# A change to a kernel

A Trainium2 kernel in Tile. Each change is traced through the code before it is run; then its result is given, and at the end why.

## The inputs

From the reference program:

~~~python
D_MODEL = 2048
BATCH = 1
SEQ = 256
DEPTH = 1
H_A = 8
KV_A = 2
HPG_A = H_A // KV_A
HD_A = 128
L_CMP = 32
STRIDE_CMP = 16
L_SEL = 64
N_SEL = 8
WIN_A = 512
H_B = 8
KV_B = 2
HPG_B = H_B // KV_B
HD_B = 64
WIN_B = 128
H_C = 4
HD_C = 128
BLK_C = 256
TOPK_C = 3
Q_BLOCK = 128
GATHER_CHUNK = 64
N_GROUPS = 4
EXP_PER_GROUP = 8
N_EXPERTS = N_GROUPS * EXP_PER_GROUP
D_EXPERT = 256
TOPK_EXPERT = 2
LN_EPS = 1e-5
NEG_INF = -1e30
Q_A_W = H_A * HD_A
KV_A_W = 3 * 2 * KV_A * HD_A
GATE_A_W = 3 * H_A
Q_B_W = H_B * HD_B
KV_B_W = KV_B * HD_B
C_W = H_C * HD_C
MERGE_W = 3 * D_MODEL
IN_WIDTHS = (Q_A_W, KV_A_W, GATE_A_W, Q_B_W, KV_B_W, KV_B_W, C_W, C_W, C_W, MERGE_W)
D_IN = sum(IN_WIDTHS)
kernel_name = 'hybrid_nsa_swa_moba_hmoe'
~~~

The reference program's inputs, by name, type and shape:

~~~text
x: float32 [1, 256, 2048]
w_in: float32 [1, 2048, 11032]
nsa_cmp_pos: float32 [1, 2, 32, 128]
nsa_cmp_w: float32 [1, 2, 32, 128, 128]
sink_b: float32 [1, 8]
w_br_a: float32 [1, 1024, 2048]
w_br_b: float32 [1, 512, 2048]
w_br_c: float32 [1, 512, 2048]
w_out: float32 [1, 2048, 2048]
ln1_g: float32 [1, 2048]
ln1_b: float32 [1, 2048]
w_group: float32 [1, 2048, 4]
b_group: float32 [1, 4]
w_router: float32 [1, 2048, 32]
b_router: float32 [1, 32]
w_gate: float32 [1, 32, 2048, 256]
w_up: float32 [1, 32, 2048, 256]
w_down: float32 [1, 32, 256, 2048]
ln2_g: float32 [1, 2048]
ln2_b: float32 [1, 2048]
~~~

## The kernel

This version passes the check below. Parts that the changes do not touch are left out, as marked.

~~~python
import math
from contextlib import ExitStack
import concourse.bass as bass
import concourse.tile as tile
from concourse import mybir
from concourse.masks import make_identity
from concourse._compat import with_exitstack
F32 = mybir.dt.float32
F32R = mybir.dt.float32r
I32 = mybir.dt.int32
AF = mybir.ActivationFunctionType
ALU = mybir.AluOpType
AX = mybir.AxisListType
PSUM = bass.MemoryType.PSUM
P = 128
T = 256
NB = 2
D = 2048
KD = D // P
# ... lines 20 to 22 left out
BIG = 1.0e30
EPS = 1e-5
ALPHA = 2.0 ** 0.25
NE = 32
DE = 256
CAP = 32
NQ = NE // 4
MAX_EXT = 15
IF_AT = 5
KC = 8
LAST = ((0, 512), (512, 512), (1024, 512), (1536, 256), (1792, 256))
V_SLC, V_WIN, V_B, V_C, V_G = 0, 256, 512, 640, 1152
@with_exitstack
def hybrid_layer(ctx, tc, ins, out, taps=None):
    nc = tc.nc
    ve, sc, pe, gp = nc.vector, nc.scalar, nc.tensor, nc.gpsimd
# ... lines 39 to 41 left out
    cst = ctx.enter_context(tc.tile_pool(name="cst", bufs=1, side="left"))
    ident = cst.tile([P, P], F32, name="ident")
    make_identity(nc, ident)
    def const(shape, nm, dt=F32):
        return cst.tile([P, *shape], dt, name=nm)
    def iota(alloc, nm, shape, pattern, base, mult):
        t = alloc(shape, nm)
        gp.iota(t, pattern=pattern, base=base, channel_multiplier=mult, allow_small_or_imprecise_dtypes=True)
# ... lines 50 to 62 left out
    psb = psb_stack.enter_context(tc.tile_pool(name="psb", bufs=1, space=PSUM, reuse_waits="tile"))
# ... lines 64 to 66 left out
    zp = z_stack.enter_context(tc.tile_pool(name="zp", bufs=1, side="right", reuse_waits="tile"))
    def psum_mm(name):
        return psa.tile([P, 512], F32, tag="mm", bufs=4, name=name)
    def split(hi, lo, src):
        sc.copy(out=hi, in_=src)
        ve.tensor_tensor(out=lo, in0=src, in1=hi.bitcast(F32), op=ALU.subtract)
    def load_chunk(src, shape, name):
        raw = w_pool.tile([P, *shape], F32, tag="raw", bufs=3, name=f"raw_{name}")
        nc.sync.dma_start(out=raw, in_=src)
# ... lines 76 to 79 left out
    def split_chunk(src, a, b, name, parts=1):
        raw = load_chunk(src, [a, b], name)
        wh, wl = halves(a, b, name)
        for i in range(0, a, a // parts):
            c = slice(i, i + a // parts)
# ... lines 85 to 98 left out
    for i, tag in ((2, "oh"), (3, "ol")):
        pair = o_pool.tile([P, 2, KD, P], F32R, tag=tag, name=f"z{i}hl")
        zfirst.append((pair[:, 0], pair[:, 1]))
    def load_x(k0, k1, cuts=1):
        raw = xg.tile([P, k1 - k0, T], F32, tag="gm", bufs=6, name=f"raw_x{k0}")
        n = (k1 - k0) // cuts
        for c in range(cuts):
            def part(c=c):
                s, d = slice(k0 + c * n, k0 + c * n + n), slice(c * n, c * n + n)
                nc.sync.dma_start(out=raw[:, d, :], in_=ins["xT"][:, s, :])
                split(xh[:, s, :], xl[:, s, :], raw[:, d, :])
            yield part
    def load_z(blocks, k0, k1):
        n = k1 - k0
        raw = w_pool.tile([P, len(blocks), n, P], F32, tag="raw", bufs=3, name=f"raw_z{blocks[0]}_{k0}")
        for j, i in enumerate(blocks):
            def part(j=j, i=i):
                nc.sync.dma_start(out=raw[:, j], in_=ins["wz"][i][:, k0:k1])
                for q in range(0, n, 4):
                    c = slice(k0 + q, k0 + q + 4)
# ... lines 119 to 134 left out
    nc.sync.dma_start(out=pos_sb, in_=ins["pos"])
    sink_bc = zp.tile([P, 8], F32, name="sink_bc")
    nc.sync.dma_start(out=sink_bc, in_=ins["sink"].partition_broadcast(P))
    dist = zp.tile([P, 2, P], F32, name="dist")
    gp.iota(dist, pattern=[[-P, 2], [-1, P]], base=P, channel_multiplier=1, allow_small_or_imprecise_dtypes=True)
    mask = zp.tile([P, 2, P], F32, name="mask")
    gp.memset(mask, 0.0)
    gp.affine_select(out=mask[:, 0, :], in_=mask[:, 0, :], pattern=[[1, P]], compare_op=ALU.is_gt,
                     fill=-BIG, base=0, channel_multiplier=-1)
    gp.affine_select(out=mask[:, 1, :], in_=mask[:, 1, :], pattern=[[-1, P]], compare_op=ALU.is_ge,
                     fill=-BIG, base=0, channel_multiplier=1)
# ... lines 146 to 148 left out
    gp.iota(distc, pattern=[[P, 2], [-16, 15]], base=-31, channel_multiplier=1, allow_small_or_imprecise_dtypes=True)
    ve.tensor_scalar(out=okc, in0=distc, scalar1=0.0, scalar2=None, op0=ALU.is_ge)
    ve.tensor_scalar(out=maskc, in0=okc, scalar1=1.0, scalar2=BIG, op0=ALU.subtract, op1=ALU.mult)
    sel_k = zp.tile([P, 30], F32, name="sel_k")
    sel_v = zp.tile([P, 2, 4, 32], F32, name="sel_v")
    gp.memset(sel_k, 0.0)
    gp.memset(sel_v, 0.0)
    for par in range(2):
        gp.affine_select(out=sel_k, in_=sel_k, pattern=[[-1, 30]], compare_op=ALU.not_equal, fill=1.0,
                         base=-32 * par, channel_multiplier=1)
        for g in range(2):
            gp.affine_select(out=sel_v[:, g], in_=sel_v[:, g], pattern=[[0, 4], [-1, 32]], compare_op=ALU.not_equal,
                             fill=1.0, base=-(64 + 32 * par + 15 * g), channel_multiplier=1)
# ... lines 162 to 164 left out
    def project(dst, scale=1.0):
# ... lines 166 to 169 left out
        else:
            wh, wl = split_chunk(ins["wz"][i], KD, P, f"z{i}", 4 if i < NF + 2 else 1)
# ... lines 172 to 175 left out
        sc.activation(out=part, in_=ps[:, T:2 * T], func=AF.Copy, scale=scale)
        ve.scalar_tensor_tensor(out=dst, in0=ps[:, :T], scalar=scale, in1=part, op0=ALU.mult, op1=ALU.add)
    def zt(nm, nblk, tag=None, bufs=1):
# ... lines 179 to 181 left out
    gp.memset(cin_all[:, :, :, 30:32], 0.0)
    for kv in range(2):
# ... lines 184 to 186 left out
        src = cin_all[:, kv]
        for g in range(2):
            win = t[:, g, :].rearrange("p (n l) -> p l n", l=16)
            for h in range(2):
                ve.tensor_tensor(
                    out=src[:, 16 * h:16 * h + 16, 15 * g:15 * g + 15], in0=win[:, :, h:h + 15],
                    in1=pos_sb[:, kv, 16 * h:16 * h + 16].unsqueeze(2).to_broadcast([P, 16, 15]), op=ALU.add)
        cin.append(src)
    psc = psb.tile([P, 512], F32, tag="o", bufs=1, name="pscmp")
    def cmp_chunk(c):
        raw = load_chunk(ins["cmpw"][c], [2, 8, P], f"cw{c}")
# ... lines 198 to 228 left out
    ve.tensor_copy(out=csum, in_=psc[:, 0:P])
# ... lines 230 to 235 left out
    ve.tensor_copy(out=kcmp.rearrange("p g n -> p (g n)"), in_=psk[:, 0:30])
    ve.tensor_copy(out=vcmp.rearrange("p g d -> p (g d)"), in_=psk[:, P:3 * P])
    vs = zp.tile([P, NB, NVT * NV], F32, tag="vs", name="vs")
    def project_tok(evac, src, ncol, name, ah=xh, al=xl, k0=0, nk=KD, cuts=1, parts=1):
        w = ncol // cuts
        pss = [[psum_mm(f"ps{name}_{tb}_{h}")[:, 0:w] for tb in range(NB)] for h in range(cuts)]
        for c in range(nk // 4):
            wh, wl = split_chunk(src[c], 4, ncol, f"{name}_{c}", parts)
            for h in range(cuts):
                cols = slice(h * w, h * w + w)
                for tb in range(NB):
                    t = slice(tb * P, tb * P + P)
                    for k4 in range(4):
                        k = k0 + 4 * c + k4
                        for j, (a, b) in enumerate(((ah, wh), (ah, wl), (al, wh))):
# ... lines 251 to 255 left out
    for n in range(NVT):
        project_tok(lambda tb, p_: sc.copy(out=vs[:, tb, n * NV:(n + 1) * NV], in_=p_), ins["wv"][n], NV, f"v{n}")
    ge = zp.tile([P, NB, 8, 3], F32, name="ge")
    glog = vs[:, :, V_G:V_G + 24].rearrange("p b (h c) -> p b h c", c=3)
    ve.tensor_scalar(out=ge, in0=glog, scalar1=-80.0, scalar2=None, op0=ALU.max)
    sc.activation(out=ge, in_=ge, func=AF.Exp, scale=-1.0)
    ve.tensor_scalar(out=ge, in0=ge, scalar1=1.0, scalar2=None, op0=ALU.add)
# ... lines 263 to 266 left out
    def after(first, ins_, why):
        tc.add_manual_dep(ins_.ins, first.ins.name,
                          mybir.DependencyInfo(mybir.DependencyClass.NoSync, mybir.DependencyReason.DATA), reason=why)
    def later(fn):
        pending.append(fn)
    def run_pending(tr):
        fns = pending[:]
        pending.clear()
        for fn in fns:
            first = fn()
            if tr is not None:
                after(tr, first, "output products go behind the next transposes")
# ... lines 279 to 284 left out
    def attn_probs(name, ps, bias, bias0, sink=None, gate=None):
        s = zp.tile([P, 3 * P], F32, tag="sprob", bufs=3, name=f"s_{name}")
        st = zp.tile([P, 8], F32, tag="sstat", bufs=4, name=f"st_{name}")
        init = -3.0e38 if sink is None else sink
        ve.tensor_tensor_reduce(out=s[:, 0:P], in0=ps[:, 0:P], in1=bias0, scale=1.0, scalar=init,
                                op0=ALU.add, op1=ALU.max, accum_out=st[:, 0:1])
        ve.tensor_tensor_reduce(out=s[:, P:3 * P], in0=ps[:, P:3 * P], in1=bias, scale=1.0, scalar=init,
                                op0=ALU.add, op1=ALU.max, accum_out=st[:, 1:2])
        ve.tensor_scalar(out=st[:, 2:4], in0=st[:, 0:2], scalar1=-1.0, scalar2=None, op0=ALU.mult)
        sc.activation(out=s[:, 0:P], in_=s[:, 0:P], func=AF.Exp, bias=st[:, 2:3], accum_out=st[:, 4:5])
        last_exp[0] = sc.activation(out=s[:, P:3 * P], in_=s[:, P:3 * P], func=AF.Exp, bias=st[:, 3:4],
                                    accum_out=st[:, 5:6])
        if sink is not None:
            last_exp[0] = sc.activation(out=st[:, 6:8], in_=st[:, 2:4], func=AF.Exp, bias=sink)
            ve.tensor_tensor(out=st[:, 4:6], in0=st[:, 4:6], in1=st[:, 6:8], op=ALU.add)
        if gate is not None:
            ve.tensor_tensor(out=st[:, 4:6], in0=st[:, 4:6], in1=gate, op=ALU.mult)
        ve.reciprocal(out=st[:, 4:6], in_=st[:, 4:6])
        ve.tensor_scalar(out=s[:, 0:P], in0=s[:, 0:P], scalar1=st[:, 4:5], scalar2=None, op0=ALU.mult)
        ve.tensor_scalar(out=s[:, P:3 * P], in0=s[:, P:3 * P], scalar1=st[:, 5:6], scalar2=None, op0=ALU.mult)
        pt = psb.tile([P, 512], F32, tag="t", bufs=1, name=f"pt_{name}")
        for j in range(3):
            tr = pe.transpose(pt[:, j * P:(j + 1) * P], s[:, j * P:(j + 1) * P], ident)
        pT = zp.tile([P, 3 * P], F32, tag="pT", bufs=3, name=f"pT_{name}")
        sc.copy(out=pT, in_=pt[:, 0:3 * P])
        run_pending(tr)
        return pT
    def attn_out(po, pT, v0, v1, start, stop):
        first = pe.matmul(po[:, 0:2 * P], v0, pT[:, 0:2 * P], start=start, stop=False)
        pe.matmul(po[:, P:2 * P], v1, pT[:, 2 * P:3 * P], start=False, stop=stop)
        return first
    def evac_o(po, p0, p1, chunk):
        sc.copy(out=oh_[p0:p1, chunk, :], in_=po[p0:p1, :T])
        ve.tensor_tensor(out=ol_[p0:p1, chunk, :], in0=po[p0:p1, :T],
                         in1=oh_[p0:p1, chunk, :].bitcast(F32), op=ALU.subtract)
    def cmp_probs(i, q):
        g = i // 4
        ps = psb.tile([P, 512], F32, tag="s", bufs=2, name=f"psc{i}")
        pv = ps[:, 0:30].rearrange("p (b n) -> p b n", b=2)
        for tb in range(NB):
# ... lines 325 to 327 left out
        ve.scalar_tensor_tensor(out=s, in0=distc, scalar=-(2.0 ** -(i + 1)), in1=pv, op0=ALU.mult, op1=ALU.add)
        ve.tensor_tensor(out=s, in0=s, in1=maskc, op=ALU.add)
        ve.tensor_reduce(out=mx, in_=s, axis=AX.X, op=ALU.max)
        ve.tensor_tensor(out=s, in0=s, in1=mx.unsqueeze(2).to_broadcast([P, 2, 15]), op=ALU.subtract)
        last_exp[0] = sc.activation(out=s, in_=s, func=AF.Exp)
        ve.tensor_reduce(out=mx, in_=s, axis=AX.X, op=ALU.add)
        ve.tensor_tensor(out=mx, in0=mx, in1=ge[:, :, i, 0], op=ALU.mult)
        ve.reciprocal(out=mx, in_=mx)
        ve.tensor_tensor(out=s, in0=s, in1=okc, op=ALU.mult)
        ve.tensor_tensor(out=s, in0=s, in1=mx.unsqueeze(2).to_broadcast([P, 2, 15]), op=ALU.mult)
        pt = psb.tile([P, 512], F32, tag="t", bufs=1, name=f"ptc{i}")
        for tb in range(NB):
            tr = pe.transpose(pt[0:15, tb * P:(tb + 1) * P], s[:, tb, :], ident)
        cT = zp.tile([P, T], F32, tag="cT", bufs=2, name=f"cT{i}")
        sc.copy(out=cT[0:15, :], in_=pt[0:15, 0:T])
        run_pending(tr)
        return cT
    for i in range(8):
# ... lines 346 to 357 left out
        bias = zp.tile([P, 2, P], F32, tag="bias", bufs=2, name=f"bias{i}")
        ve.scalar_tensor_tensor(out=bias[:, 1, :], in0=dist[:, 1, :], scalar=-slope, in1=mask[:, 1, :],
                                op0=ALU.mult, op1=ALU.add)
        ve.tensor_scalar(out=bias[:, 0, :], in0=dist[:, 0, :], scalar1=-slope, scalar2=None, op0=ALU.mult)
        bf = bias.rearrange("p a b -> p (a b)")
        b0 = bias[:, 1, :]
# ... lines 364 to 369 left out
        for br, (kt, vo) in enumerate(((kslc, V_SLC), (kwin, V_WIN))):
            nm = f"a{br}_{i}"
            pT = attn_probs(nm, *attn_scores((nm, qa[:, 0], kt[:, g])), bf, b0, gate=ge[:, :, i, br + 1])
            def branch_out(i=i, br=br, pT=pT, c0=vo + g * P, po=po):
                first = attn_out(po[0], pT, vs[:, 0, c0:c0 + P], vs[:, 1, c0:c0 + P], False, br == 1)
                if br == 1:
                    evac_o(po[0], 0, P, i)
                return first
            later(branch_out)
        if i < 4:
            both = []
            for h, gb_ in ((i, 0), (i + 4, 64)):
                both.append((f"b{h}", qbs[i][gb_:gb_ + 64], kb[gb_:gb_ + 64, 0]))
            pTs = []
            for h, ps in zip((i, i + 4), attn_scores(*both)):
                biasw = zp.tile([P, 2, P], F32, tag="biasw", bufs=2, name=f"biasw{h}")
                ve.scalar_tensor_tensor(out=biasw, in0=dist, scalar=-(2.0 ** -(h + 1)), in1=mask, op0=ALU.mult, op1=ALU.add)
                pTs.append(attn_probs(f"b{h}", ps, biasw.rearrange("p a b -> p (a b)"), b0 if h == i else biasw[:, 1, :],
                                      sink=sink_bc[:, h:h + 1]))
            def b_out(i=i, pTs=pTs):
                po = psb.tile([P, 512], F32, tag="o", bufs=1, name=f"pob{i}")
                first = None
                for c, n, blk, p in ((0, 2 * P, 0, 0), (P, P, 1, 2 * P)):
                    for j, pT in enumerate(pTs):
                        c0 = V_B + 64 * j
                        op = pe.matmul(po[64 * j:64 * j + 64, c:c + n], vs[:, blk, c0:c0 + 64], pT[:, p:p + n],
                                       start=(blk == 0), stop=(blk == 1))
                        first = first or op
                evac_o(po, 0, P, 8 + i)
                return first
            later(b_out)
        if i % 2 == 1:
            pT = attn_probs(f"c{i}", *attn_scores((f"c{i}", qm[:, 0], km[:, 0])), bf, b0)
            def c_out(i=i, c=i // 2, pT=pT):
                po = psb.tile([P, 512], F32, tag="o", bufs=1, name=f"poc{i}")
                c0 = V_C + c * P
                first = attn_out(po, pT, vs[:, 0, c0:c0 + P], vs[:, 1, c0:c0 + P], True, True)
                evac_o(po, 0, P, 12 + c)
                return first
# ... lines 409 to 415 left out
    gp.memset(ones, 1.0)
    ln1 = const([512], "ln1")
    gp.memset(ln1, 0.0)
    for j, nm in enumerate(("ln1_g", "ln1_b")):
        nc.sync.dma_start(out=ln1[4 * j:4 * j + 4, :], in_=ins[nm].rearrange("o (n f) -> (o n) f", n=4))
    nc.sync.dma_start(out=rbias, in_=ins["br"].partition_broadcast(P))
    nc.sync.dma_start(out=g1T, in_=ins["ln1_gT"])
    nc.sync.dma_start(out=b1T, in_=ins["ln1_bT"])
    psc_stack = ExitStack()
    psc = psc_stack.enter_context(tc.tile_pool(name="psc", bufs=1, space=PSUM, reuse_waits="tile"))
    mp = phase_a.enter_context(tc.tile_pool(name="mp", bufs=1, side="right", reuse_waits="tile"))
# ... lines 427 to 430 left out
    nc.sync.dma_start(out=wrg, in_=ins["wr"])
    gm = {}
    def gate_tile(n, b):
        i = 3 * n + b
        t = xg.tile([P, NB, 512], F32, tag="gm", bufs=6, name=f"gm{i}")
        project_tok(lambda tb, p_: sc.copy(out=t[:, tb, :], in_=p_), ins["wg"][i], 512, f"g{i}")
# ... lines 437 to 442 left out
    ve.tensor_tensor(out=rtmp, in0=wrg, in1=b1T.unsqueeze(2).to_broadcast([P, KD, 36]), op=ALU.mult)
    ve.tensor_reduce(out=rsum[:, 0, :], in_=rtmp.rearrange("p k c -> p c k"), axis=AX.X, op=ALU.add)
    ve.tensor_tensor(out=wrg, in0=wrg, in1=g1T.unsqueeze(2).to_broadcast([P, KD, 36]), op=ALU.mult)
    ve.tensor_reduce(out=rsum[:, 1, :], in_=wrg.rearrange("p k c -> p c k"), axis=AX.X, op=ALU.add)
    prs = psc.tile([P, 512], F32, tag="tr", bufs=2, name="prs")
    pe.matmul(prs[:, 0:72], ones, rsum.rearrange("p a c -> p (a c)"), start=True, stop=True)
    ve.tensor_tensor(out=rbias, in0=rbias, in1=prs[:, 0:36], op=ALU.add)
    ve.tensor_scalar(out=rsum[:, 1, :], in0=prs[:, 36:72], scalar1=1.0 / D, scalar2=None, op0=ALU.mult)
    ve.tensor_tensor(out=wrg, in0=wrg, in1=rsum[:, 1:2, :].to_broadcast([P, KD, 36]), op=ALU.subtract)
    for n in range(4):
        for b, (k0, nk) in enumerate(((0, 8), (8, 4), (12, 4))):
            g = gm[n, b]
            sg = sc.activation(out=g, in_=g, func=AF.Sigmoid)
            tc.add_manual_dep(sg.ins, last_exp[0].ins.name,
                              mybir.DependencyInfo(mybir.DependencyClass.NoSync, mybir.DependencyReason.DATA),
                              reason="one table switch")
            def merge(tb, p_):
                ve.tensor_tensor(out=g[:, tb], in0=g[:, tb], in1=p_, op=ALU.mult)
                if b:
                    ve.tensor_tensor(out=gm[n, 0][:, tb], in0=gm[n, 0][:, tb], in1=g[:, tb], op=ALU.add)
            project_tok(merge, ins["wbr"][n][k0 // 4:], 512, f"b{n}{b}", oh_, ol_, k0, nk)
        for tb in range(NB):
            pt = psc.tile([P, 4, P], F32, tag="tr", bufs=2, name=f"psm{n}{tb}")
            for d in range(4):
                pe.transpose(pt[:, d, :], gm[n, 0][:, tb, d * P:(d + 1) * P], ident)
            t = slice(tb * P, tb * P + P)
            split(mh[:, 4 * n:4 * n + 4, t], ml[:, 4 * n:4 * n + 4, t], pt)
# ... lines 470 to 474 left out
    r = e1.tile([P, NB, D], F32, name="res")
# ... lines 476 to 478 left out
    gp.memset(eps, EPS)
    pl = [psc.tile([P, 36], F32, tag=f"lg{tb}", bufs=1, name=f"pl{tb}") for tb in range(NB)]
    for n in range(4):
        xt = mp.tile([P, NB, 512], F32, tag="xt", bufs=2, name=f"xt{n}")
        nc.sync.dma_start(out=xt, in_=ins["x"][:, :, n * 512:(n + 1) * 512].rearrange("b p f -> p b f"))
        cuts = 2 if n == 3 else 1
        w = 512 // cuts
        def residual(tb, p_, h=0):
            cs = slice(n * 512 + h * w, n * 512 + h * w + w)
            ve.scalar_tensor_tensor(out=r[:, tb, cs], in0=xt[:, tb, h * w:h * w + w], scalar=ALPHA, in1=p_, op0=ALU.mult, op1=ALU.add)
            ve.bn_stats(out=st1[:, tb, n + h, :], in_=r[:, tb, cs])
        project_tok(residual, ins["wo"][n], 512, f"o{n}", mh, ml, cuts=cuts)
        if n == 2:
            sc.activation(out=warm, in_=st1[:, 0, 2, 1:2], func=AF.Sqrt, scale=0.0, bias=eps)
        rT = mp.tile([P, NB, 4, P], F32, tag="rT", bufs=1, name=f"rT{n}")
        for h in range(cuts):
            dd = range(h * 4 // cuts, (h + 1) * 4 // cuts)
            for tb in range(NB):
                pt = psc.tile([P, 4, P], F32, tag="tr", bufs=2, name=f"psr{n}{tb}{h}")
                for d in dd:
                    pe.transpose(pt[:, d, :], r[:, tb, n * 512 + d * P:n * 512 + (d + 1) * P], ident)
                (ve.tensor_copy if tb and n == 3 else sc.copy)(out=rT[:, tb, dd[0]:dd[-1] + 1], in_=pt[:, dd[0]:dd[-1] + 1])
            for tb in range(NB):
                for d in dd:
                    k = 4 * n + d
                    pe.matmul(pl[tb], rT[:, tb, d, :], wrg[:, k, :], start=(k == 0), stop=(k == KD - 1))
    phase_a.close()
    psc_stack.close()
    psa_stack.close()
    def sb_pool(nm, side):
        return ctx.enter_context(tc.tile_pool(name=nm, bufs=1, side=side, reuse_waits="tile"))
    rgl = sb_pool("rgl", "left")
    xep = sb_pool("xep", "left")
    rga = sb_pool("rga", "right")
    rgw = [sb_pool(f"rgw{i}", "right") for i in range(3)]
    xp = sb_pool("xp", "right")
    rp = sb_pool("rp", "right")
# ... lines 516 to 531 stand in the diff
        return ws
    def load_d(qd, c):
        w = ring(f"wd{qd}_{c}")
        nc.sync.dma_start(out=w, in_=ins["wd"][qd, c].rearrange("p e f d -> p (e f d)"))
        return w.rearrange("p (e f d) -> p e f d", e=4, f=2)
    def load_last(h):
        w = ring(f"wdl{h}")[:, 0:2048]
# ... lines 539 to 548 stand in the diff
        mv = const([NB, 2], f"mv{nm}")
        rs = const([NB, 2], f"rs{nm}")
        for tb in range(NB):
            ve.bn_aggr(out=mv[:, tb, :], in_=st[:, tb, :, :])
        sc.activation(out=rs[:, :, 0], in_=mv[:, :, 1], func=AF.Sqrt, bias=eps)
        ve.reciprocal(out=rs[:, :, 0], in_=rs[:, :, 0])
        return mv, rs
    pad(rp, 320, "pad_e")
    mv1, rs1 = norm_stats(st1, "1")
    ve.scalar_tensor_tensor(out=rs1[:, :, 1], in0=mv1[:, :, 0], scalar=-1.0, in1=rs1[:, :, 0], op0=ALU.mult, op1=ALU.mult)
    rev = iota(small, "rev", [8], [[-1, 8]], 8, 0)
    lg = small([NB, 36], "lg")
    for tb in range(NB):
        ve.scalar_tensor_tensor(out=lg[:, tb, :], in0=pl[tb], scalar=rs1[:, tb, 0:1], in1=rbias, op0=ALU.mult, op1=ALU.add)
    gl_, el = lg[:, :, 0:4], lg[:, :, 4:36].rearrange("p b (g e) -> p b g e", g=4)
    def rev_bc(n, shape):
        t = rev[:, 8 - n:8]
        for _ in range(len(shape) - 2):
            t = t.unsqueeze(1)
        return t.to_broadcast(shape)
    class FirstMax:
        def __init__(self, src, nm):
            self.src, self.shape = src, list(src.shape)
            self.m = small(self.shape[1:-1] + [1], f"m_{nm}")
            self.k = small(self.shape[1:], f"k_{nm}")
            self.km = small(self.shape[1:-1] + [1], f"km_{nm}")
        def steps(self):
            n = self.shape[-1]
            return [
                lambda: ve.tensor_reduce(out=self.m, in_=self.src, axis=AX.X, op=ALU.max),
                lambda: ve.tensor_tensor(out=self.k, in0=self.src, in1=self.m.to_broadcast(self.shape), op=ALU.is_equal),
                lambda: ve.tensor_tensor(out=self.k, in0=self.k, in1=rev_bc(n, self.shape), op=ALU.mult),
                lambda: ve.tensor_reduce(out=self.km, in_=self.k, axis=AX.X, op=ALU.max),
                lambda: ve.tensor_tensor(out=self.k, in0=self.k, in1=self.km.to_broadcast(self.shape), op=ALU.is_equal),
            ]
    el2 = small([NB, 4, 8], "el2")
    f1, f2, fg = FirstMax(el, "e1"), FirstMax(el2, "e2"), FirstMax(gl_, "g")
    for a_, b_ in zip(f1.steps(), fg.steps()):
        a_()
        b_()
    ve.scalar_tensor_tensor(out=el2, in0=f1.k, scalar=-2.0 * BIG, in1=el, op0=ALU.mult, op1=ALU.add)
    for a_ in f2.steps():
        a_()
    gb = fg.k.unsqueeze(3).to_broadcast([P, NB, 4, 8])
    asg = small([NB, 4, 8], "asg")
    ve.tensor_tensor(out=asg, in0=f1.k, in1=f2.k, op=ALU.add)
    ve.tensor_tensor(out=asg, in0=asg, in1=gb, op=ALU.mult)
    rows = {}
    filler = [None]
    def row_pair(n, behind=None):
        for j in range(2):
            ps = rows[n, j] = psm.tile([P, 512], F32, tag=("sc", "dn")[j], bufs=2, name=f"ln1_{n}{j}")
            for h in (0, 256):
                filler[0] = op = pe.matmul(ps[:, h:h + 256], ident[:, 4 * j + n:4 * j + n + 1].to_broadcast([P, P]), ln1[:, h:h + 256],
                          start=True, stop=True)
                if behind is not None:
                    after(behind, op, "rows wait for the first experts")
    row_pair(0)
    row_pair(1)
    tri = rp.tile([P, 2, P], F32, tag="hT", bufs=1, name="tri")[:, 0, :]
    gp.affine_select(out=tri, in_=ones, pattern=[[1, P]], compare_op=ALU.is_gt, fill=0.0, base=0, channel_multiplier=-1)
    iot = iota(small, "iot", [P], [[1, P]], 1, 0)
    af = asg.rearrange("p b g e -> p b (g e)")
    pp = psm.tile([P, 3, NE], F32, tag="sm", bufs=1, name="pp")
    pp_op = pe.matmul(pp[:, 0, :], tri, af[:, 0, :], start=True, stop=True)
    after(filler[0], pp_op, "rows fill the wait for the routing")
    pe.matmul(pp[:, 1, :], ones, af[:, 0, :], start=True, stop=False)
    pe.matmul(pp[:, 1, :], tri, af[:, 1, :], start=False, stop=True)
    posm = small([NB, NE], "posm")
    ve.scalar_tensor_tensor(out=posm, in0=pp[:, 0:2, :], scalar=1.0, in1=af, op0=ALU.add, op1=ALU.mult)
    def slots_of(G, cw, nm):
        ps = psm.tile([P, 512], F32, tag="sm", bufs=1, name=f"psl{nm}")
        n = cw.shape[-1]
        for tb in range(NB):
# ... lines 623 to 645 stand in the diff
    def back_onehot(ps, parts, token_col, nm):
        wsl = rp.tile([P, 2], F32, tag="wsl", bufs=2, name=f"wsl{nm}")
        GT = xp.tile([P, T], F32, tag="GT", bufs=1, name=f"GT{nm}")
        for (p0, p1, col) in parts:
            ve.tensor_copy(out=wsl[p0:p1, 0:1], in_=ps[p0:p1, col:col + 1])
        ve.tensor_copy(out=wsl[:, 1:2], in_=ps[:, token_col:token_col + 1])
        for tb in range(NB):
            ve.tensor_scalar(out=GT[:, tb * P:(tb + 1) * P], in0=iot, scalar1=float(tb * P), scalar2=wsl[:, 1:2],
                             op0=ALU.add, op1=ALU.is_equal)
        return wsl, GT
    def gather(G, xe, c, nm):
        ps = psm.tile([P, 512], F32, tag="xt", bufs=2, name=f"psx{nm}{c}")[:, 0:2 * P].rearrange("p (a b) -> p a b", a=2)
        for kk in range(2):
            k = 2 * c + kk
            for tb in range(NB):
                pe.matmul(ps[:, kk, :], x1[:, tb, k * P:(k + 1) * P], G[:, tb, :], start=(tb == 0), stop=(tb == 1))
        for kk in range(2):
            k = 2 * c + kk
            if c % 2 == 0:
                sc.activation(out=xe[:, k, :], in_=ps[:, kk, :], func=AF.Identity, scale=g1T[:, k:k + 1], bias=b1T[:, k:k + 1])
            else:
                ve.tensor_scalar(out=xe[:, k, :], in0=ps[:, kk, :], scalar1=g1T[:, k:k + 1], scalar2=b1T[:, k:k + 1],
                                 op0=ALU.mult, op1=ALU.add)
    def onehots(qd):
        G = xp.tile([P, NB, P], F32, tag="G", bufs=1, name=f"G{qd}")
        op = ve.tensor_tensor(
            out=G.rearrange("p b (e s) -> p b e s", e=4),
            in0=iot[:, 0:CAP].unsqueeze(1).unsqueeze(1).to_broadcast([P, NB, 4, CAP]),
# ... lines 674 to 696 stand in the diff
        for f in range(2):
            for e in range(4):
                op = pe.matmul(ps[e * CAP:(e + 1) * CAP, :], hT[:, f, e * CAP:(e + 1) * CAP], wdn[:, e, f, :],
                               start=(f == 0), stop=(f == 1), tile_position=(0, e * CAP))
        return ps, op
    G0, g0_op = onehots(0)
    x1 = xp.tile([P, NB, D], F32, name="x1")
    for n in range(4):
        c = slice(n * 512, n * 512 + 512)
        for tb in range(NB):
            sc.activation(out=x1[:, tb, c], in_=r[:, tb, c], func=AF.Identity, scale=rs1[:, tb, 0:1], bias=rs1[:, tb, 1:2])
    def residual(n):
        c = slice(n * 512, n * 512 + 512)
        for tb in range(NB):
            first = ve.scalar_tensor_tensor(out=r[:, tb, c], in0=x1[:, tb, c], scalar=ALPHA, in1=rows[n, 0], op0=ALU.mult, op1=ALU.mult)
            tc.add_manual_dep(first.ins, g0_op.ins.name,
                              mybir.DependencyInfo(mybir.DependencyClass.NoSync, mybir.DependencyReason.DATA),
                              reason="routing goes first")
            ve.scalar_tensor_tensor(out=r[:, tb, c], in0=rows[n, 1], scalar=ALPHA, in1=r[:, tb, c], op0=ALU.mult, op1=ALU.add)
    pg0 = quad_gu(G0, ws0, "q0")
    gex = small([NB, 4], "gex")
    gw = small([NB, 1], "gw")
    ve.tensor_tensor(out=gex, in0=gl_, in1=fg.m.to_broadcast([P, NB, 4]), op=ALU.subtract)
    sc.activation(out=gex, in_=gex, func=AF.Exp)
    ve.tensor_reduce(out=gw, in_=gex, axis=AX.X, op=ALU.add)
    w2 = small([NB, 4, 1], "w2")
    w1 = small([NB, 4, 1], "w1")
    ve.tensor_tensor(out=w2, in0=f2.m, in1=f1.m, op=ALU.subtract)
    sc.activation(out=w2, in_=w2, func=AF.Exp)
    ve.tensor_scalar(out=w1, in0=w2, scalar1=1.0, scalar2=None, op0=ALU.add)
    ve.tensor_tensor(out=w1, in0=w1, in1=gw.unsqueeze(2).to_broadcast([P, NB, 4, 1]), op=ALU.mult)
    ve.reciprocal(out=w1, in_=w1)
    ve.tensor_tensor(out=w2, in0=w2, in1=w1, op=ALU.mult)
    for f_, w_ in ((f1, w1), (f2, w2)):
        ve.tensor_tensor(out=f_.k, in0=f_.k, in1=w_.to_broadcast([P, NB, 4, 8]), op=ALU.mult)
    ve.tensor_tensor(out=f1.k, in0=f1.k, in1=f2.k, op=ALU.add)
    comb = small([NB, NE + 1], "comb")
    ve.tensor_tensor(out=comb[:, :, 0:NE].rearrange("p b (g e) -> p b g e", g=4), in0=f1.k, in1=gb, op=ALU.mult)
    gp.iota(comb[:, :, NE:NE + 1], pattern=[[P, NB], [0, 1]], base=1, channel_multiplier=1,
            allow_small_or_imprecise_dtypes=True)
    pc = psm.tile([P, NE], F32, tag="sm", bufs=1, name="pc")
# ... lines 738 to 743 left out
    ve.tensor_copy(out=cnt, in_=pc)
    ve.tensor_scalar(out=ext, in0=cnt, scalar1=float(CAP), scalar2=None, op0=ALU.is_gt)
    ve.scalar_tensor_tensor(out=ext, in0=cnt, scalar=float(CAP + P), in1=ext, op0=ALU.is_gt, op1=ALU.add)
    ve.tensor_reduce(out=n_ext, in_=ext, axis=AX.X, op=ALU.add)
    ve.tensor_copy(out=n_ext_i, in_=n_ext)
    residual(0)
    residual(1)
    for n in (2, 3):
        row_pair(n, gu_op[0])
        residual(n)
    def crowded():
        total = nc.values_load(n_ext_i[0:1, 0:1], min_val=0, max_val=MAX_EXT)
        with tc.If(total > 0):
# ... lines 757 to 760 left out
            for sft in (1, 2, 4, 8, 16):
                ve.tensor_copy(out=cum[:, 1 - cur, 0:sft], in_=cum[:, cur, 0:sft])
                ve.tensor_tensor(out=cum[:, 1 - cur, sft:], in0=cum[:, cur, sft:], in1=cum[:, cur, 0:NE - sft], op=ALU.add)
# ... lines 764 to 767 left out
            quad_of = iota(small, "quad_of", [NQ, 4], [[1, NQ], [0, 4]], 0, 0).rearrange("p q e -> p (q e)")
            ve.memset(jt, 0.0)
            with tc.For_i(0, total, 1):
# ... lines 771 to 776 left out
                def pick(dst, src):
                    ve.tensor_tensor(out=tmp, in0=ohe, in1=src, op=ALU.mult)
                    ve.tensor_reduce(out=dst, in_=tmp, axis=AX.X, op=ALU.add)
# ... lines 780 to 782 left out
                pick(v[:, 4:5], quad_of)
                ve.scalar_tensor_tensor(out=v[:, 5:6], in0=v[:, 4:5], scalar=-4.0, in1=v[:, 0:1], op0=ALU.mult, op1=ALU.add)
                ve.tensor_copy(out=ei, in_=v[:, 4:6])
                ve.tensor_tensor(out=v[:, 1:2], in0=jt, in1=v[:, 1:2], op=ALU.subtract)
                ve.tensor_scalar(out=v[:, 1:2], in0=v[:, 1:2], scalar1=float(P), scalar2=float(CAP), op0=ALU.mult, op1=ALU.add)
                cj = rp.tile([P, NB, 2], F32, tag="ocj", bufs=1, name="ocj")
                ve.tensor_copy(out=cj[:, :, 1:2], in_=comb[:, :, NE:NE + 1])
                G = xp.tile([P, NB, P], F32, tag="G", bufs=1, name="Gx")
                for tb in range(NB):
                    pick(v[:, 2:3], posm[:, tb, :])
                    ve.tensor_tensor(out=v[:, 2:3], in0=v[:, 2:3], in1=v[:, 1:2], op=ALU.subtract)
                    ve.tensor_scalar(out=G[:, tb, :], in0=iot, scalar1=v[:, 2:3], scalar2=None, op0=ALU.is_equal)
                    pick(cj[:, tb, 0:1], comb[:, tb, 0:NE])
                rq = nc.sync.value_load(ei[0:1, 0:1], min_val=0, max_val=NQ - 1)
                re = nc.sync.value_load(ei[0:1, 1:2], min_val=0, max_val=3)
                ws = []
                for h in range(2):
                    w = ring(f"wguo{h}").rearrange("p (c x) -> p c x", c=4)
                    nc.sync.dma_start(out=w, in_=ins["wgu"][bass.ds(rq, 1), 4 * h:4 * h + 4, :, bass.ds(re, 1)]
                                      .rearrange("q c p e k f -> p (q c) (e k f)"))
                    ws.append(w)
                wd = ring("wdo").rearrange("p (c x) -> p c x", c=4)
                nc.sync.dma_start(out=wd, in_=ins["wd"][bass.ds(rq, 1), :, :, bass.ds(re, 1)]
                                  .rearrange("q c p e f d -> p (q c) (e f d)"))
                xo = gather_x("xo")
                for c in range(KC):
                    gather(G, xo, c, "ox")
                wsl, GT = back_onehot(slots_of(G, cj, "ox"), ((0, P, 0),), 1, "ox")
                pg = psm.tile([P, 512], F32, tag="gu", bufs=1, name="pgo")
                for k in range(KD):
                    pe.matmul(pg, xo[:, k, :], ws[k // 8][:, k % 8 // 2, k % 2 * 512:(k % 2 + 1) * 512],
                              start=(k == 0), stop=(k == KD - 1))
                hT = glu(pg, wsl, "ox")
                for c0 in range(0, D, 512):
                    ps = psm.tile([P, 512], F32, tag="dn", bufs=2, name=f"psdo{c0}")
                    for f in range(2):
# ... lines 819 to 891 stand in the diff
    f = lambda a: np.ascontiguousarray(a)
    x = np.asarray(inputs["x"])[0]
    w_in = np.asarray(inputs["w_in"])[0]
    A = {}
    A["x"] = f(x.reshape(NB, P, D))
    A["xT"] = f(x.T.reshape(KD, P, T).transpose(1, 0, 2))
    qa, kva, ga = 0, 1024, 2560
    qb, kb, vb, qc, kc, vc, gmo = 2584, 3096, 3224, 3352, 3864, 4376, 4888
    kv = lambda br, w, g: kva + ((br * 2 + w) * 2 + g) * 128
    starts = [kv(0, 0, 0), kv(0, 0, 1), kv(0, 1, 0), kv(0, 1, 1), kv(1, 0, 0), kv(1, 0, 1), kv(2, 0, 0), kv(2, 0, 1)]
    blocks = [np.arange(s, s + 128) for s in starts + [kb]]
    for i in range(8):
        blocks.append(np.arange(qa + 128 * i, qa + 128 * i + 128))
        if i < 4:
            blocks.append(np.concatenate([np.arange(qb + 64 * h, qb + 64 * h + 64) for h in (i, 4 + i)]))
        if i % 2 == 1:
            blocks.append(np.arange(kc + 64 * (i - 1), kc + 64 * (i - 1) + 128))
            blocks.append(np.arange(qc + 64 * (i - 1), qc + 64 * (i - 1) + 128))
    cols = np.concatenate(blocks)
    A["wz"] = f(w_in[:, cols].reshape(KD, P, NZ, P).transpose(2, 1, 0, 3))
    vcols = np.concatenate([np.arange(kv(1, 1, 0), kv(1, 1, 0) + 256), np.arange(kv(2, 1, 0), kv(2, 1, 0) + 256),
                            np.arange(vb, vb + 128), np.arange(vc, vc + 512), np.arange(ga, ga + 24)])
    A["wv"] = f(w_in[:, vcols].reshape(4, 4, P, NVT, NV).transpose(3, 0, 2, 1, 4))
    A["wg"] = f(w_in[:, gmo:].reshape(4, 4, P, 3, 4, 512).transpose(4, 3, 0, 2, 1, 5).reshape(12, 4, P, 4, 512))
    A["cmpw"] = f(np.asarray(inputs["nsa_cmp_w"])[0].reshape(2, 4, 8, P, P).transpose(1, 3, 0, 2, 4))
    A["pos"] = f(np.asarray(inputs["nsa_cmp_pos"])[0].transpose(2, 0, 1))
    A["sink"] = f(np.asarray(inputs["sink_b"])[0])
    rows_b = np.concatenate([np.arange(64 * h, 64 * h + 64) for i in range(4) for h in (i, 4 + i)])
    wbr = np.concatenate([np.asarray(inputs["w_br_a"])[0], np.asarray(inputs["w_br_b"])[0][rows_b],
                          np.asarray(inputs["w_br_c"])[0]], 0)
    tile4 = lambda w: f(w.reshape(4, 4, P, 4, 512).transpose(3, 0, 2, 1, 4))
    A["wbr"] = tile4(wbr)
    A["wo"] = tile4(np.asarray(inputs["w_out"])[0])
    for n in ("ln1_g", "ln1_b", "ln2_g", "ln2_b"):
        A[n] = f(np.asarray(inputs[n]).reshape(1, D))
    for n in ("ln1_g", "ln1_b"):
# ... lines 928 to 933 left out
    A["wgu"] = f(np.concatenate([wg, wu], -1).reshape(NQ, 4, KC, 2, P, 2 * DE).transpose(0, 2, 4, 1, 3, 5))
    A["wd"] = f(np.asarray(inputs["w_down"])[0].reshape(NQ, 4, 2, P, 4, 512).transpose(0, 4, 3, 1, 2, 5))
    A["wdl"] = f(A["wd"][NQ - 1, 3].reshape(P, 4, 2, 2, 256).transpose(3, 0, 1, 2, 4))
    return A
def kernel(**inputs):
# ... lines 939 to 942 left out
    ins = {n: nc.dram_tensor(n, a.shape, mybir.dt.from_np(a.dtype), kind="ExternalInput").ap() for n, a in arrays.items()}
    out = nc.dram_tensor("out", (NB, P, D), F32, kind="ExternalOutput").ap()
    with tile.TileContext(nc) as tc:
        hybrid_layer(tc, ins, out)
    r = run_bass_kernel_spmd(nc, [arrays], core_ids=[0])
    return r.results[0]["out"].reshape(1, T, D)
~~~

## The check

Each version is built for the chip and then run in the instruction-level simulator with its race detector on. The run must end, and the outputs must be finite and agree with the reference within bounds. A version can fail by a data race, a semaphore race, a deadlock, NaN or inf, wrong values, a read of memory that it has not written, or a refusal by the build. The simulator fills memory that was never written with NaN and refuses most reads of bytes that still belong to an earlier tile. Tile gives a tile its slot at its first write; tiles of one tag take their slots in the order in which the code first writes them, while other ready work may be reordered; a deadlock over slots is found when the kernel is built.

## Change 1, to the kernel above

~~~diff
--- before.py
+++ after.py
@@ -516,16 +516,27 @@
     rgm = sb_pool("rgm", "right")
     psm = ctx.enter_context(tc.tile_pool(name="psm", bufs=1, space=PSUM, reuse_waits="tile"))
     slots = [(p_, n_) for p_, n_ in ((ring0, 1), (rgl, 2), (rga, 2), *((q_, 1) for q_ in rgw), (rgm, 2)) for _ in range(n_)]
-    ring_no = [0]
-    def ring(nm):
-        pool, bufs = slots[ring_no[0] % len(slots)]
-        ring_no[0] += 1
+    def ring(nm, keep=False):
+        pool, bufs = slots.pop(0)
+        if not keep:
+            slots.append((pool, bufs))
         return pool.tile([P, 4096], F32, tag="ring", bufs=bufs, name=nm)
     def gather_x(nm):
         return xep.tile([P, KD, P], F32, tag="xe", bufs=1, name=nm)
+    ln2, acc = {}, {}
+    def norm_row(t, src):
+        nc.sync.dma_start(out=t[0:1, :], in_=src)
+        gp.partition_broadcast(t, t[0:1, :])
+        return t
+    def load_ln2():
+        rows2 = ring("ln2", keep=True)
+        for i, nm_ in enumerate(("ln2_g", "ln2_b")):
+            ln2[i] = norm_row(rows2[:, i * D:(i + 1) * D], ins[nm_])
     def load_gu(qd):
         ws = []
         for c in range(KC):
+            if qd == NQ - 1 and c == 1:
+                load_ln2()
             w = ring(f"wgu{qd}_{c}")
             nc.sync.dma_start(out=w, in_=ins["wgu"][qd, c].rearrange("p e k f -> p (e k f)"))
             ws.append(w.rearrange("p (e k f) -> p e k f", e=4, k=2))
@@ -539,10 +550,6 @@
         nc.sync.dma_start(out=w, in_=ins["wdl"][h].rearrange("p e f d -> p (e f d)"))
         return w.rearrange("p (e f d) -> p e f d", e=4, f=2)
     ws0 = load_gu(0)
-    def norm_row(t, src):
-        nc.sync.dma_start(out=t[0:1, :], in_=src)
-        gp.partition_broadcast(t, t[0:1, :])
-        return t
     def small(shape, nm, dt=F32):
         return rp.tile([P, *shape], dt, name=nm)
     def norm_stats(st, nm):
@@ -623,23 +630,26 @@
             pe.matmul(ps[:, 0:n], G[:, tb, :], cw[:, tb, :], start=(tb == 0), stop=(tb == NB - 1))
         return ps
     scattered = [None]
-    def combine_back(y, GT, c0, nm, done=None, behind=None):
+    def combine_back(y, GT, c0, nm, done=None, banks=(("sc", 2), ("sc", 2))):
         c = slice(c0, c0 + y.shape[-1])
         for tb in range(NB):
-            ps = psm.tile([P, 512], F32, tag="sc", bufs=2, name=f"psy{nm}{tb}{c0}")[:, 0:y.shape[-1]]
-            op = scattered[0] = pe.matmul(ps, GT[:, tb * P:(tb + 1) * P], y, start=True, stop=True)
-            if behind is not None and tb == 0:
-                after(behind, op, "the last columns go first")
+            ps = psm.tile([P, 512], F32, tag=banks[tb][0], bufs=banks[tb][1], name=f"psy{nm}{tb}{c0}")[:, 0:y.shape[-1]]
+            op = pe.matmul(ps, GT[:, tb * P:(tb + 1) * P], y, start=True, stop=True)
+            if scattered[0] is not None:
+                after(scattered[0], op, "outputs in the order of their columns")
+                scattered[0] = op
             ve.tensor_tensor(out=r[:, tb, c], in0=r[:, tb, c], in1=ps, op=ALU.add)
             if done:
                 done(tb)
-    def glu(pg, wsl, nm):
+    def glu(pg, wsl, nm, between=None):
         hs = rp.tile([P, DE], F32, tag="hs", bufs=1, name=f"hs{nm}")
         sc.activation(out=hs, in_=pg[:, 0:DE], func=AF.Silu)
         ve.scalar_tensor_tensor(out=hs, in0=hs, scalar=wsl[:, 0:1], in1=pg[:, DE:2 * DE], op0=ALU.mult, op1=ALU.mult)
         pt = psm.tile([P, 512], F32, tag="sm", bufs=1, name=f"pth{nm}")
         for f in range(2):
-            pe.transpose(pt[:, f * P:(f + 1) * P], hs[:, f * P:(f + 1) * P], ident)
+            op = pe.transpose(pt[:, f * P:(f + 1) * P], hs[:, f * P:(f + 1) * P], ident)
+            if between and f == 0:
+                after(between(gu_op[0]), op, "offsets fill the wait for the last gates")
         hT = rp.tile([P, 2, P], F32, tag="hT", bufs=1, name=f"hT{nm}")
         ve.tensor_copy(out=hT, in_=pt[:, 0:2 * P].rearrange("p (f s) -> p f s", f=2))
         return hT
@@ -674,23 +684,27 @@
             in1=posm[:, :, 4 * qd:4 * qd + 4].unsqueeze(3).to_broadcast([P, NB, 4, CAP]), op=ALU.is_equal)
         return G, op
     gu_op = [None]
-    def quad_gu(G, ws, nm):
+    def quad_gu(G, ws, nm, before_last=None):
         xe = gather_x(f"xe{nm}")
         pg = psm.tile([P, 512], F32, tag="gu", bufs=1, name=f"pg{nm}")
         gather(G, xe, 0, nm)
         for c in range(KC):
             if c + 1 < KC:
                 gather(G, xe, c + 1, nm)
+            elif before_last:
+                last = before_last(gu_op[0])
             for kk in range(2):
                 k = 2 * c + kk
                 for e in range(4):
                     gu_op[0] = pe.matmul(pg[e * CAP:(e + 1) * CAP, :], xe[:, k, e * CAP:(e + 1) * CAP],
                                          ws[c][:, e, kk, :], start=(k == 0), stop=(k == KD - 1), tile_position=(0, e * CAP))
+                    if before_last and c == KC - 1 and kk == 0 and e == 0:
+                        after(last, gu_op[0], "offsets fill the wait for the last weights")
         return pg
-    def down_out(ps, GT, c0, nm, done=None, behind=None):
+    def down_out(ps, GT, c0, nm, *tail):
         y = rp.tile([P, 512], F32, tag="y", bufs=2, name=f"y{nm}{c0}")[:, 0:ps.shape[-1]]
         sc.copy(out=y, in_=ps)
-        combine_back(y, GT, c0, nm, done, behind)
+        combine_back(y, GT, c0, nm, *tail)
     def quad_down(wdn, hT, c0, nm):
         n = wdn.shape[-1]
         ps = psm.tile([P, 512], F32, tag="dn", bufs=2, name=f"psd{nm}{c0}")[:, 0:n]
@@ -819,73 +833,101 @@
                         pe.matmul(ps, hT[:, f, :], wd[:, c0 // 512, f * 512:(f + 1) * 512], start=(f == 0), stop=(f == 1))
                     down_out(ps, GT, c0, "ox")
                 ve.tensor_scalar(out=jt, in0=jt, scalar1=1.0, scalar2=None, op0=ALU.add)
+    def offset(n, tb, tag, bufs=2):
+        def fill(behind):
+            ps = acc[n, tb] = psm.tile([P, 512], F32, tag=tag, bufs=bufs, name=f"psn{n}{tb}")
+            op = pe.matmul(ps, ident, ln2[1][:, n * 512:(n + 1) * 512], start=True, stop=False)
+            after(behind, op, "offsets fill a wait")
+            return op
+        return fill
+    def offsets(*fills):
+        def fill(behind):
+            for f_ in fills:
+                behind = f_(behind)
+            return behind
+        return fill
     for qd in range(NQ):
         nm = f"q{qd}"
+        end = qd == NQ - 1
         if qd == IF_AT:
             crowded()
         G = onehots(qd)[0] if qd else G0
-        pg = quad_gu(G, load_gu(qd), nm) if qd else pg0
+        pg = quad_gu(G, load_gu(qd), nm, offsets(offset(0, 0, "xt"), offset(0, 1, "xt")) if end else None) if qd else pg0
         wsl, GT = back_onehot(slots_of(G, comb, nm), [(e * CAP, (e + 1) * CAP, 4 * qd + e) for e in range(4)], NE, nm)
-        hT = glu(pg, wsl, nm)
-        if qd == NQ - 1:
+        hT = glu(pg, wsl, nm, offset(1, 0, "sc") if end else None)
+        if end:
             break
         for c in range(4):
             ps, _ = quad_down(load_d(qd, c), hT, 512 * c, nm)
             down_out(ps, GT, 512 * c, nm)
     sc.activation(out=warm, in_=hT[:, 0, 0:1], func=AF.Sqrt, scale=0.0, bias=eps)
+    ln2_g, ln2_b = ln2[0], ln2[1]
     st2 = small([NB, len(LAST), 6], "st2")
-    ln2 = {}
-    downs = []
-    for n, (c0, nc_) in enumerate(LAST):
-        def stats(tb, n=n, c0=c0, nc_=nc_):
-            ve.bn_stats(out=st2[:, tb, n, :], in_=r[:, tb, c0:c0 + nc_])
-        wd = load_d(NQ - 1, n) if n < 3 else load_last(n - 3)
-        if n == 0:
-            rows2 = ring("ln2")
-            for i, nm_ in enumerate(("ln2_g", "ln2_b")):
-                ln2[i] = norm_row(rows2[:, i * D:(i + 1) * D], ins[nm_])
-        downs.append((*quad_down(wd, hT, c0, nm), c0, stats))
-        if n == len(LAST) - 2:
-            continue
-        behind = None
-        for ps, op, c, st in downs:
-            behind = downs[-1][1] if len(downs) > 1 and c != c0 else None
-            down_out(ps, GT, c, nm, st, behind)
-        downs = []
-    ln2_g, ln2_b = ln2[0], ln2[1]
-    acc = {}
-    for (n, tb), tag, bufs in (((0, 0), "xt", 2), ((0, 1), "xt", 2), ((1, 0), "gu", 1), ((1, 1), "sm", 1)):
-        ps = acc[n, tb] = psm.tile([P, 512], F32, tag=tag, bufs=bufs, name=f"psn{n}{tb}")
-        after(scattered[0], pe.matmul(ps, ident, ln2_b[:, n * 512:(n + 1) * 512], start=True, stop=False), "offsets fill a wait")
+    def gain(tb, n):
+        c = slice(n * 512, n * 512 + 512)
+        ve.tensor_tensor(out=r[:, tb, c], in0=r[:, tb, c], in1=ln2_g[:, c], op=ALU.mult)
+    def last_down(n):
+        c0, nc_ = LAST[n]
+        ps, op = quad_down(load_d(NQ - 1, n) if n < 3 else load_last(n - 3), hT, c0, nm)
+        if scattered[0] is not None:
+            after(scattered[0], op, "outputs in the order of their columns")
+        scattered[0] = op
+        return ps
+    def last_out(n, ps):
+        c0, nc_ = LAST[n]
+        down_out(ps, GT, c0, nm, lambda tb: ve.bn_stats(out=st2[:, tb, n, :], in_=r[:, tb, c0:c0 + nc_]),
+                 (("gu", 1), ("sm", 1)))
+    d0 = last_down(0)
+    scattered[0] = offset(1, 1, "sc")(scattered[0])
+    last_out(0, d0)
+    d1 = last_down(1)
+    last_out(1, d1)
+    for n in range(2):
+        for tb in range(NB):
+            gain(tb, n)
+    d2 = last_down(2)
+    d3 = last_down(3)
+    last_out(2, d2)
+    d4 = last_down(4)
+    last_out(3, d3)
+    last_out(4, d4)
+    offsets(offset(2, 0, "dn"), offset(2, 1, "dn"))(scattered[0])
     mv2, rs2 = norm_stats(st2, "2")
     ve.scalar_tensor_tensor(out=rs2[:, :, 1], in0=mv2[:, :, 0], scalar=-1.0, in1=rs2[:, :, 0], op0=ALU.mult, op1=ALU.mult)
-    dg = xp.tile([P, NB, P], F32, tag="G", bufs=1, name="dg")
-    for tb in range(NB):
-        ve.tensor_scalar(out=dg[:, tb, :], in0=ident, scalar1=rs2[:, tb, 0:1], scalar2=None, op0=ALU.mult)
+    dgs = xp.tile([P, NB, P], F32, tag="GT", bufs=1, name="dgs")
+    dgr = xp.tile([P, NB, P], F32, tag="G", bufs=1, name="dgr")
+    for dg, i in ((dgs, 1), (dgr, 0)):
+        for tb in range(NB):
+            sc.activation(out=dg[:, tb, :], in_=ident, func=AF.Copy, scale=rs2[:, tb, i:i + 1])
     def centred(tb, c):
         v = r[:, tb, c]
         ve.scalar_tensor_tensor(out=v, in0=v, scalar=mv2[:, tb, 0:1], in1=ln2_g[:, c], op0=ALU.subtract, op1=ALU.mult)
         return v
+    def by_sum(n, tb):
+        c = slice(n * 512, n * 512 + 512)
+        v = r[:, tb, c]
+        pe.matmul(acc[n, tb], dgs[:, tb, :], ln2_g[:, c], start=False, stop=True)
+        ve.scalar_tensor_tensor(out=v, in0=v, scalar=rs2[:, tb, 0:1], in1=acc[n, tb], op0=ALU.mult, op1=ALU.add)
+        nc.sync.dma_start(out=out[tb, :, c], in_=v)
+    def by_copy(n, tb):
+        c = slice(n * 512, n * 512 + 512)
+        v = centred(tb, c)
+        pe.matmul(acc[n, tb], dgr[:, tb, :], v, start=False, stop=True)
+        sc.copy(out=v, in_=acc[n, tb])
+        sc.dma_start(out=out[tb, :, c], in_=v)
     def finish(tb, c0, w):
         c = slice(c0, c0 + w)
         v = centred(tb, c)
         ve.scalar_tensor_tensor(out=v, in0=v, scalar=rs2[:, tb, 0:1], in1=ln2_b[:, c], op0=ALU.mult, op1=ALU.add)
         nc.sync.dma_start(out=out[tb, :, c], in_=v)
-    finish(0, 1024, 512)
-    for n, tb in acc:
-        c = slice(n * 512, n * 512 + 512)
-        v = centred(tb, c)
-        pe.matmul(acc[n, tb], dg[:, tb, :], v, start=False, stop=True)
-        sc.copy(out=v, in_=acc[n, tb])
-        sc.dma_start(out=out[tb, :, c], in_=v)
-    for tb, c0, w in ((0, 1536, 512), (1, 1536, 256)):
-        c = slice(c0, c0 + w)
-        v = r[:, tb, c]
-        sc.activation(out=v, in_=v, func=AF.Identity, scale=rs2[:, tb, 0:1], bias=rs2[:, tb, 1:2])
-        gp.tensor_tensor(out=v, in0=v, in1=ln2_g[:, c], op=ALU.mult)
-        gp.tensor_tensor(out=v, in0=v, in1=ln2_b[:, c], op=ALU.add)
-        nc.sync.dma_start(out=out[tb, :, c], in_=v)
-    finish(1, 1024, 512)
+    by_copy(2, 0)
+    by_sum(0, 0)
+    by_copy(2, 1)
+    by_sum(0, 1)
+    by_sum(1, 0)
+    by_sum(1, 1)
+    finish(0, 1536, 512)
+    finish(1, 1536, 256)
     finish(1, 1792, 256)
 def pack(inputs):
     import numpy as np
~~~

### Trace

1. Hunks in order.
 - `ring` pops from `slots`, and `keep=True` does not put the entry back.
 - `norm_row` moves up. `load_ln2` is called inside `load_gu(NQ-1)` before chunk 1.
 - `combine_back` gains `banks` and a chain through `scattered[0]`.
 - `glu` gains `between`. `quad_gu` gains `before_last`. `down_out` gains `*tail`.
 - `offset`/`offsets` open PSUM groups: (0,0),(0,1) on "xt", (1,0),(1,1) on "sc", (2,0),(2,1) on "dn".
 - The last quad's tail becomes `last_down`/`last_out`, with scatters on "gu" and "sm".
 - The norm tail gains `dgs` (tag "GT") and `dgr` (tag "G"), `by_sum` and `by_copy`; the `finish` calls change.

2. Ring rotation. `slots` has 1+2+2+3+2 = 10 entries; index 0 is ring0, 1-2 rgl, 3-4 rga, 5-7 rgw, 8-9 rgm. Without `keep`, pop and append equals the old modulo.
 - Draws: `ws0` 8 and quad 0 downs 4 give 12; quads 1 to 4 reach 60; `crowded()` adds 3 (`wguo0`, `wguo1`, `wdo`), 63; quad 5 reaches 75; quad 6 reaches 87.
 - Quad 7: `wgu7_0` is draw 87, entry 7. `ln2` is draw 88, entry 8 (rgm), and that entry leaves.
 - Then `wgu7_1` entry 9 (rgm), c=2..7 entries 0..5, `wd7_0` entry 6, `wd7_1` entry 7, `wd7_2` entry 9 again, `wdl0` entry 0, `wdl1` entry 1.

3. Question: can `wd7_2` in rgm wait on `ln2`, which lives to the end? rgm has `bufs=2`. `ln2` and `wgu7_1` hold the two slots. `wgu7_1` is freed after the c=1 gate matmuls. Slots come from a free pool, so `wd7_2` can take that one and needs nothing from `ln2`. A strictly rotating pool would deadlock here, but allocation from free slots closes it.

4. Does `ln2` exist before its first read? The call is `quad_gu(G, load_gu(qd), nm, offsets(...))`, so `load_ln2` runs while arguments are built. The fills run later, inside `quad_gu`. `norm_row` writes row 0 by DMA, then `partition_broadcast` fills all 128 partitions of each 2048-column half. `ln2[1]` is columns 2048..4095, written before the offset matmul in traced order, so the dependency is tracked. `norm_row` is now defined above its use.

5. PSUM banks: sc 2, dn 2, sm 1, xt 2, gu 1, eight in all, unchanged.
 - "xt": at c=7 the gathers 0..7 are already traced; `psn00` takes the slot of `psx` 6, `psn01` that of `psx` 7, each after evacuation. No later "xt" user exists, since `crowded()` ran at quad 5.
 - "sc": quad 6's scatters, then `psn10` in `glu`, then `psn11` after `d0`. Quad 7's scatters use gu/sm, so nothing else asks for "sc".
 - "gu": `pg` of quad 7 is last read in `glu`; tb=0 scatters follow one at a time.
 - "sm": `pth` is read into `hT`, then tb=1 scatters.
 - "dn": d0..d4, then `psn20`, `psn21`. d2 takes d0's slot, d3 takes d1's, d4 needs d2's copy to `y`, and the two offsets need d3's and d4's copies. All are upstream.

6. Manual edges: is there a cycle? The chain is d0, `psn11`, scatters 0, d1, scatters 1, d2, d3, scatters 2, d4, scatters 3, scatters 4, `psn20`, `psn21`.
 - d3 comes before scatters 2; its slot needs only d1's copy. d4's slot needs d2's copy, and `y2` needs `y0` released by scatters 0. Every wait points backwards.
 - In quads 0 to 6 and in the loop, `scattered[0]` is None, so no edge crosses the If.
 - `quad_gu`: the first gate matmul at c=7 waits for `psn01`, which needs the evacuation of `psx` 7 and `ln2`. `ln2` waits only for quad 6's gate matmuls of chunk 3. No loop.

7. `glu`: `op = pe.transpose(...)` is traced first, then `between(gu_op[0])` traces the offset, and `after(...)` makes the transpose wait for the later-traced offset. Every other printed edge points to an earlier instruction. Does the offset depend on the transpose? It reads `ident` and `ln2[1]` and writes an "sc" bank; its slot needs quad 6's scatters and their vector adds, none of which needs quad 7's transpose. The graph is acyclic. Edges are recorded and drawn at compile time, and instructions leave a priority heap, so a forward edge should order them. How the builder treats it is not printed.

8. Accumulation. Each offset has `start=True, stop=False` and is alone in its bank until the final matmul with `start=False`. The Trainium skill's PSUM page says `first_mm` clears the bits of the whole bank in the written quadrants only. The scatters' and downs' `start=True` hit other banks, and a live tile keeps its bank. The sum is kept.

9. Values. `gain` multiplies r by g for columns 0..1023, after `bn_stats` of outputs 0 and 1, which are traced earlier and read the same r.
 - `by_sum`: acc = b + (-mean·rstd)·g through the diagonal `dgs` (i=1); then v = (r·g)·rstd + acc. That is the norm.
 - `by_copy`: v = (r-mean)·g, and `dgr` (i=0) multiplies by rstd onto b. Correct.
 - Coverage: tb 0 and 1 for n=0,1 by sum, n=2 by copy; `finish` covers 1536..2047 for tb 0, and 1536..1791 plus 1792..2047 for tb 1. Each column is stored once.

10. Operands. `by_sum` on the vector engine has one PSUM input, `acc`, with r in SBUF and a [P,1] scalar; the PSUM page permits one. `gain` has two full-partition SBUF inputs in one quadrant start. `sc.activation(func=AF.Copy, scale=rs2[:, tb, i:i+1])` is a new form: Copy with a pointer scale. The ScalarE pages give scale as an immediate or a per-partition pointer, whatever table is read, and mention special operand handling for Copy without a ban. Bias is left at its default.

11. Space and lifetimes. `dgs` [P,2,128] equals GT's 256 columns; `GT` is last read by the final scatters, before `rs2` exists. `dgr` matches "G". No pool grows. `down_out(..., *tail)` maps to `done, banks`, and in the loop the defaults are two "sc" entries, bufs 2. `last_out`'s lambda binds its own `n`, `c0`, `nc_`, and is called at once. `st2` receives all five widths.

12. Weighing. No fault is established. The riskiest new access is `wd7_2` beside the kept `ln2` in rgm, closed by taking a free slot after `wgu7_1`'s gates. Leftover doubts are the forward edge in `glu` (deadlock or build refusal) and Copy with a pointer scale (refusal). The forecast is a pass.

Verdict before the run: it passes the check (chance of passing: 77 in 100).

### Result

The version passed the check. It also gave the right result on a Trainium2 chip.

## Why change 1 passed

A near version deadlocked:

~~~text
DeadlockException: Deadlock detected!
Tile wd7_1_7909 (needed by I-7910, InstDMACopy from kernel.py::535) is waiting for a slot of tag 'ring' of pool 'rgw2' (bufs=1); all of that tag's slots are held by ln2_7713.
If the tiles on a line above must be live at the same time, raise bufs= for their tag or give some of them another tag.
  line 987, in kernel: with tile.TileContext(nc) as tc:
~~~

From that version to this one:

~~~diff
--- before.py
+++ after.py
@@ -517,14 +517,25 @@
     psm = ctx.enter_context(tc.tile_pool(name="psm", bufs=1, space=PSUM, reuse_waits="tile"))
     slots = [(p_, n_) for p_, n_ in ((ring0, 1), (rgl, 2), (rga, 2), *((q_, 1) for q_ in rgw), (rgm, 2)) for _ in range(n_)]
-    ring_no = [0]
-    def ring(nm):
-        pool, bufs = slots[ring_no[0] % len(slots)]
-        ring_no[0] += 1
+    def ring(nm, keep=False):
+        pool, bufs = slots.pop(0)
+        if not keep:
+            slots.append((pool, bufs))
         return pool.tile([P, 4096], F32, tag="ring", bufs=bufs, name=nm)
     def gather_x(nm):
         return xep.tile([P, KD, P], F32, tag="xe", bufs=1, name=nm)
+    ln2, acc = {}, {}
+    def norm_row(t, src):
+        nc.sync.dma_start(out=t[0:1, :], in_=src)
+        gp.partition_broadcast(t, t[0:1, :])
+        return t
+    def load_ln2():
+        rows2 = ring("ln2", keep=True)
+        for i, nm_ in enumerate(("ln2_g", "ln2_b")):
+            ln2[i] = norm_row(rows2[:, i * D:(i + 1) * D], ins[nm_])
     def load_gu(qd):
         ws = []
         for c in range(KC):
+            if qd == NQ - 1 and c == 1:
+                load_ln2()
             w = ring(f"wgu{qd}_{c}")
             nc.sync.dma_start(out=w, in_=ins["wgu"][qd, c].rearrange("p e k f -> p (e k f)"))
@@ -540,8 +551,4 @@
         return w.rearrange("p (e f d) -> p e f d", e=4, f=2)
     ws0 = load_gu(0)
-    def norm_row(t, src):
-        nc.sync.dma_start(out=t[0:1, :], in_=src)
-        gp.partition_broadcast(t, t[0:1, :])
-        return t
     def small(shape, nm, dt=F32):
         return rp.tile([P, *shape], dt, name=nm)
@@ -827,9 +834,4 @@
                     down_out(ps, GT, c0, "ox")
                 ve.tensor_scalar(out=jt, in0=jt, scalar1=1.0, scalar2=None, op0=ALU.add)
-    ln2, acc = {}, {}
-    def load_ln2():
-        rows2 = ring("ln2")
-        for i, nm_ in enumerate(("ln2_g", "ln2_b")):
-            ln2[i] = norm_row(rows2[:, i * D:(i + 1) * D], ins[nm_])
     def offset(n, tb, tag, bufs=2):
         def fill(behind):
@@ -850,6 +852,4 @@
         if qd == IF_AT:
             crowded()
-        if end:
-            load_ln2()
         G = onehots(qd)[0] if qd else G0
         pg = quad_gu(G, load_gu(qd), nm, offsets(offset(0, 0, "xt"), offset(0, 1, "xt")) if end else None) if qd else pg0
~~~

The place that could most easily break is the weight ring, because `ln2` is read until the last `finish`.

Rule (Tile's message and code): a draw cannot take a slot whose tile is freed only by work that needs that draw.

Near version: 87 draws precede quad 7, so `load_ln2()` before the gate loads takes entry 7, `rgw2`, with `bufs=1`. Eight gate loads take entries 8, 9, 0 to 5, and `wd7_0` takes 6. The rotation then returns to 7 for `wd7_1`. The message names this pair: `wd7_1_7909` waits, `ln2_7713` holds. `wd7_1` feeds the outputs and statistics that must precede `ln2`'s last readers, so the wait closes a cycle.

Here `if qd == NQ - 1 and c == 1:` lets `wgu7_0` take entry 7 first. `ln2` lands on entry 8 in `rgm`, which has two slots, and `keep=True` removes that entry. `wd7_1` reaches `rgw2` after `wgu7_0`'s matmuls; `wd7_2` reaches `rgm` through entry 9 and can have `wgu7_1`'s slot.

In the earlier passing kernel `ln2` was drawn after `wd7_0`, on entry 6, and only four more draws followed, so the rotation never came back to it. Either half of the fix alone was not run.

The trace in hindsight. Steps 2 and 3 decided it. Recounted, 87 draws precede quad 7; `wgu7_0` takes entry 7, `ln2` entry 8, `wd7_1` entry 7 again and `wd7_2` entry 9, as written.

The result settles both doubts left open: the forward edge "after(between(gu_op[0]), op" in step 7 builds without deadlock, and Copy with a pointer scale in step 10 is accepted and gives right values, on the chip as well. Step 7 rested on a builder behaviour that is not printed. The trace did not work out that drawing `ln2` one load earlier would land on the single-slot `rgw2`, though its table of draws contains that fact.

To carry over. When a long-lived tile is drawn from a rotating ring of pools, count draws to find its pool and slot number, then check whether any later draw returns to that pool before the tile's last reader and finds no other slot that can be freed.
